# A change to a kernel

A Trainium2 kernel in raw Bass. Each change is traced through the code before it is run; then its result is given, and at the end why.

## The inputs

From the reference program:

~~~python
D_MODEL = 1024
BATCH = 1
SEQ = 512
DEPTH = 2
N_MIXERS = 2
HEAD_DIM = 128
N_MAIN_HEADS = 12
N_MEM_HEADS = 4
N_MEM = 256
INNER = (N_MAIN_HEADS + N_MEM_HEADS) * HEAD_DIM
MAIN_W = N_MAIN_HEADS * HEAD_DIM
MEM_W = N_MEM_HEADS * HEAD_DIM
RET_KEY_DIM = HEAD_DIM // 2
BLOCK_Q = 128
RET_CHUNK = 128
ROPE_BASE = 10000.0
EPS = 1e-6
NEG = -1e30
FOX_IN = 3 * MAIN_W + N_MAIN_HEADS + MEM_W + INNER
RET_IN = 2 * N_MAIN_HEADS * RET_KEY_DIM + MAIN_W + MEM_W + INNER
N_FOX = len(range(0, DEPTH, N_MIXERS))
N_RET = len(range(1, DEPTH, N_MIXERS))
DEPTH_2 = 1
GRID_W = 64
CTX_LEN = 256
D_HYENA = 512
D_GLA = D_MODEL - D_HYENA
GLA_HEADS = 4
GLA_DK = D_GLA // 2
GLA_DV = D_GLA
GLA_HEAD_DK = GLA_DK // GLA_HEADS
GLA_HEAD_DV = GLA_DV // GLA_HEADS
GATE_RANK = 16
GATE_NORMALIZER = 16.0
GLA_CHUNK = 64
SHORT_CONV = 3
FILTER_EMB = 33
FILTER_BANDS = (FILTER_EMB - 1) // 2
FILTER_HIDDEN = 64
FAST_DECAY_PCT = 0.3
SLOW_DECAY_PCT = 1.5
DECAY_TARGET = 1e-2
D_FF = 4 * D_MODEL
def setup_inputs(seed=0):
    out = dict(first_inputs(seed))
    for name, value in second_inputs(seed + 1).items():
        if name != "x":
            out[name + "_2"] = value
    return out
def setup_inputs(seed=0):
    import zlib
    import numpy as np
    out = dict(_drawn_inputs(seed))
    spreads = {}
    factors = {'mem_norm_g': 8.0,
     'ctx_2': 3.322,
     'c_ctx_2': 4.573,
     'conv_b_2': 4.389,
     'gk_w_fwd_2': 3.048,
     'gk_b_fwd_2': 8.0,
     'gk_w_bwd_2': 4.036,
     'gk_b_bwd_2': 8.0,
     'gla_norm_2': 8.0,
     'norm_mlp_2': 3.795}
    for name, (base, spread) in spreads.items():
        noise = np.random.default_rng([zlib.crc32(name.encode()), seed]).standard_normal(out[name].shape)
        drawn = base * np.exp(spread * noise) if base else spread * noise
        out[name] = __import__('jax').numpy.asarray(drawn.astype(out[name].dtype))
    for name, factor in factors.items():
        out[name] = (out[name] * factor).astype(out[name].dtype)
    return out
~~~

## The kernel

This version passes the check below. Parts that the changes do not touch are left out, as marked.

~~~python
import math
from contextlib import ExitStack
import numpy as np
import concourse.bass as bass
from concourse import mybir
ALU = mybir.AluOpType
ACT = mybir.ActivationFunctionType
AX = mybir.AxisListType
F32 = mybir.dt.float32
F32R = mybir.dt.float32r
BF16 = mybir.dt.bfloat16
U32 = mybir.dt.uint32
# ... lines 13 to 22 left out
for _n, _w in (("g0", 8), ("g1", 8), ("gm", 8), ("gf", 8), ("gmix", 8), ("gmlp", 8), ("gfin", 8),
               ("bada", 48), ("cw", 36), ("cb", 12), ("hb", 4), ("gn", 1), ("bf", 1), ("c", 8),
# ... lines 25 to 31 left out
class Line:
    def __init__(self, count):
        self.count, self.work, self.seen = count, [], {}
    def wait(self, *marks):
        for c, v in marks:
            if self.seen.get(c, 0) < v:
                self.seen[c] = v
                self.work.append((None, c.sem, v))
    def quiet(self, f, *a, after=(), **k):
        self.wait(*after)
        self.work.append((f, a, k, None, 0))
    def do(self, f, *a, after=(), **k):
        self.wait(*after)
        self.count.n += 1
        self.work.append((f, a, k, self.count.sem, 1))
        return (self.count, self.count.n)
    def dma(self, f, dst, src, count, after=()):
        self.wait(*after)
        count.n += 16
        self.work.append((f, (dst, src), {}, count.sem, 16))
        return (count, count.n)
    def replay(self, eng):
        for w in self.work:
            if w[0] is None:
                eng.wait_ge(w[1], w[2])
            else:
                i = w[0](*w[1], **w[2])
                if w[3] is not None:
                    i.then_inc(w[3], w[4])
class Tiles(list):
    def __init__(self):
        super().__init__()
        self.high = []
class Bank:
    def __init__(self, ap):
        self.ap, self.free = ap, ()
def weight_plan():
    plan = []
    def pair(w, k0, k1, cols):
        for k in range(k0, k1, 4):
# ... lines 72 to 78 stand in the diff
    pair("fox", 0, 8, (4620,))
# ... lines 80 to 99 stand in the diff
            ada(left.pop())
# ... lines 101 to 113 stand in the diff
    for cols in (512, 1024, 768, 1280, 0, 256, 2560, 1536):
        pair("in2", 0, 8, (cols,))
    plan.append(("g", "in2", 0, None))
    for cols in (1792, 2048, 2304, 2816):
        pair("in2", 0, 8, (cols,))
    for n in range(4):
        pair("out2", 0, 8, (256 * n,))
    def up(g):
        for n in range(4):
            pair("up", 0, 8, (1024 * g + 256 * n,))
    def down(g):
        for n in range(4):
            pair("down", 8 * g, 8 * g + 8, (256 * n,))
    up(0)
    for g in range(1, 4):
        up(g)
        down(g - 1)
    down(3)
    return plan
def program(nc, a, out):
    with ExitStack() as stack:
        build(nc, a, out, stack)
def build(nc, a, out, stack):
    V, S, G, PE, SP = nc.vector, nc.scalar, nc.gpsimd, nc.tensor, nc.sync
    sems = []
    def count(name):
        c = Count(stack.enter_context(nc.semaphore(name)))
        sems.append(c)
        return c
    def at(name, shape, kb, dt=F32, extra=0):
        return nc.alloc_sbuf_tensor_at(name, shape, dt, offset=BASE + int(kb * KB) + extra)
    pe, dve, act, pool, sp = (Line(count("s_" + n)) for n in ("pe", "dve", "act", "pool", "sp"))
    s_raw = [count("s_raw%d" % i) for i in range(NRAW)]
    s_x, s_par = [count("s_x%d" % i) for i in range(4)], count("s_par")
    s_mem = [count("s_mem%d" % i) for i in range(2)]
# ... lines 149 to 156 left out
    X = at("X", [128, 8, T], 44)
    HH = at("HH", [128, 8, T], 60, F32R)
    HL = at("HL", [128, 8, T], 76, F32R)
# ... lines 160 to 169 left out
    small = {}
    for n, w in (("eps", 8), ("sc", 8), ("scc", 8), ("mod", 48), ("modc", 16), ("gx", 8), ("gxc", 8), ("gx2", 8), ("gfx", 8),
                 ("mx", 8), ("nmx", 8), ("sum", 8), ("rs", 8), ("cq", 48), ("tq", 16)):
        small[n] = at(n, [128, w], 0, F32, int(o1))
        o1 += 4 * w
    assert o1 <= 167.5 * KB, o1
    eps, mod, modc = small["eps"], small["mod"], small["modc"]
    def P(name, i=0, n=1):
        o = PAR[name][0] + i
        return par[:, o:o + n]
    def copy(dst, src, after=()):
        return act.do(S.activation, dst, src, ACT.Copy, after=after)
    def copy_scaled(dst, src, scale, after=()):
        return act.do(S.activation, dst, src, ACT.Copy, scale=scale, after=after)
    def afn(dst, src, f, after=(), **k):
        return act.do(S.activation, dst, src, f, after=after, **k)
    def tt(dst, x, y, op, after=()):
        return dve.do(V.tensor_tensor, dst, x, y, op, after=after)
    def ts(dst, x, s1, s2, op0, op1=None, after=()):
        if op1 is None:
            return dve.do(V.tensor_scalar, dst, x, s1, None, op0, after=after)
        return dve.do(V.tensor_scalar, dst, x, s1, s2, op0, op1, after=after)
    def stt(dst, x, s, y, op0, op1, after=()):
        return dve.do(V.scalar_tensor_tensor, out=dst, in0=x, scalar=s, in1=y, op0=op0, op1=op1, after=after)
    def vcopy(dst, src, after=()):
        return dve.do(V.tensor_copy, dst, src, after=after)
    def mm(dst, w, x, start, stop, after=(), mark=False):
        f = pe.do if mark else pe.quiet
        return f(PE.matmul, dst, w, x, start=start, stop=stop, skip_group_check=True, after=after)
    def tr(dst, x, after=(), mark=False):
        f = pe.do if mark else pe.quiet
        return f(PE.transpose, dst, x, ident[:, :], after=after)
    bank = [Bank(psum[:, i, :]) for i in range(8)]
    lot = [0]
    def halves(t, h_dst, l_dst, after, bias=None):
        return low_half(t, h_dst, l_dst, high_half(t, h_dst, after, bias), after, bias)
    def high_half(t, h_dst, after, bias=None):
        if bias is None:
            return copy(h_dst, t, after=after)
        return afn(h_dst, t, ACT.Identity, bias=bias, after=after)
    def low_half(t, h_dst, l_dst, m, after, bias=None):
        if bias is not None:
            return stt(l_dst, t, bias, h_dst.bitcast(F32), ALU.add, ALU.subtract, after=[m, *after])
        lot[0] += 1
        if lot[0] % 3:
            return pool.do(G.tensor_tensor, l_dst, t, h_dst.bitcast(F32), ALU.subtract, after=[m, *after])
        return tt(l_dst, t, h_dst.bitcast(F32), ALU.subtract, after=[m, *after])
    plan = weight_plan()
    raw_free = [[] for _ in range(NRAW)]
    w_free = [[] for _ in range(NW)]
# ... lines 220 to 227 stand in the diff
        if i >= len(plan):
            return
# ... lines 230 to 254 stand in the diff
                m2 = ts(acc, raw[:, s, :], c[:, 0:1], None, ALU.mult, after=[m, *silu_c, *ada_free[w]])
            else:
                m2 = stt(acc, raw[:, s, :], c[:, k:k + 1], acc, ALU.mult, ALU.add, after=[m, ada_mark[w]])
# ... lines 258 to 267 stand in the diff
            return False
        st["split"] += 1
        s, m = i % NRAW, landed[i]
        kind = plan[i][0]
        if kind == "ada":
            ada(plan[i][1], plan[i][2], s, m)
            load_raw()
            return split_next()
        u = st["nsplit"]
# ... lines 277 to 283 stand in the diff
        raw_free[s] = [m2]
        ready[u] = m1, m2
        load_raw()
        return True
    def take():
        u = st["take"]
        st["take"] += 1
        while st["nsplit"] <= u + 2 and split_next():
            pass
        while later and later[0][0] <= u:
            later.pop(0)[1]()
        return u % NW, ready[u]
    def release(q, m):
        w_free[q] = [m]
    def features(xh, xl, kts, n, first, last, after, banks, slot=None, by_k=False):
        q, (mh, ml) = slot or take()
        w = [wh[:, q, :].rearrange("p (k n) -> p k n", k=4), wl[:, q, :].rearrange("p (k n) -> p k n", k=4)]
        halved = isinstance(after, Tiles)
        if by_k:
            for k in range(4):
                kk = kts[k]
                for nt in range(2):
                    b, wa, wb = banks[nt], w[0][:, k, 128 * nt:128 * nt + 128], w[1][:, k, 128 * nt:128 * nt + 128]
                    s0 = first and k == 0
                    mm(b.ap[:, 0:n], wa, xh[:, kk, 0:n], s0, False, after=[mh, after.high[kk], *(b.free if s0 else ())])
                    mm(b.ap[:, 0:n], wb, xh[:, kk, 0:n], False, False, after=[ml])
                for nt in range(2):
                    b, wa = banks[nt], w[0][:, k, 128 * nt:128 * nt + 128]
                    e = mm(b.ap[:, 0:n], wa, xl[:, kk, 0:n], False, last and k == 3, mark=(k == 3), after=[after[kk]])
                    b.done = e
        for nt in range(0 if by_k else 2):
            b = banks[nt]
            for k in range(4):
                wa = w[0][:, k, 128 * nt:128 * nt + 128]
                kk = kts[k]
                s0 = first and k == 0
                af = [mh, *([after.high[kk]] if halved else after)] + (list(b.free) if s0 else [])
# ... lines 321 to 328 left out
    def tokens(xh, xl, nt_tok, kh, after, banks, slot=None):
        q, m = slot or take()
        w = [wh[:, q, :].rearrange("p (k n) -> p k n", k=4), wl[:, q, :].rearrange("p (k n) -> p k n", k=4)]
        for t in range(nt_tok):
            b = banks[t // 2]
            o = b.ap[:, 256 * (t % 2):256 * (t % 2) + 256]
            for k in range(4):
                kk = 4 * kh + k
                s0 = kh == 0 and k == 0
                af = [*m, *([after[kk]] if isinstance(after, Tiles) else after)] + (list(b.free) if s0 else [])
# ... lines 339 to 344 left out
    def unit_f(xh, xl, n=T, after=(), banks=None, by_k=False, beside=None):
        banks = banks or bank[0:2]
        for kh in range(2):
            features(xh, xl, range(4 * kh, 4 * kh + 4), n, kh == 0, kh == 1, after, banks, by_k=by_k)
            if kh == 0 and beside:
                beside()
# ... lines 351 to 355 left out
    def take_128():
        q, m = take()
# ... lines 358 to 373 left out
    M = {}
# ... lines 375 to 380 left out
    def add_square(t, n, first, after, acc=None, scale=1.0, name="acc"):
# ... lines 382 to 386 left out
        else:
            m = tt(acc[:, 0:n], acc[:, 0:n], q[:, 0:n], ALU.add, after=[m, M[name]])
        tfree[i] = [m]
        M[name] = m
# ... lines 391 to 393 left out
    def rstd(src, after, n, dim, dst, dst_free, b):
        last = M.pop("last", None)
# ... lines 396 to 400 left out
        m = afn(dst, b.ap[:, 0:n], ACT.Ln, after=[e, M["eps"], *dst_free], scale=1.0 / dim, bias=eps[:, 0:1])
        b.free = [m]
        return e, afn(dst, dst, ACT.Exp, after=[m], scale=-0.5)
    def acc_rstd(n, free=(), b=bank[6]):
# ... lines 405 to 407 left out
    def normed(src, g, rm, n, xh, xl, after, bias=None, ks=range(8), before=None, scale=None):
        scale = scale or R
        ms, low = Tiles(), []
        def finish_low():
            i, *a = low.pop()
            if k < 2:
                lot[0] = 2
            ms.append(low_half(*a))
            tfree[i] = [ms[-1]]
        for k in ks:
# ... lines 418 to 420 left out
            b = None if bias is None else bias(k)
            mh = high_half(t[:, 0:n], xh[:, k, 0:n], [m, *after], b)
            ms.high.append(mh)
            if low:
                finish_low()
            low.append((i, t[:, 0:n], xh[:, k, 0:n], xl[:, k, 0:n], mh, [m, *after], b))
# ... lines 427 to 436 left out
    m_xs = [sp.dma(SP.dma_start, X[:, 2 * i:2 * i + 2, :], a["xT"][:, 2 * i:2 * i + 2, :], s_x[i]) for i in range(4)]
    for _ in range(2):
# ... lines 439 to 445 left out
    for _ in range(NRAW - 3):
        load_raw()
    m = dve.do(V.memset, eps[:, 0:1], 1e-6)
    M["eps"] = dve.do(V.memset, one, 1.0)
    def scaled_halves(src, g, k, xh, xl, ms, m_in, free=()):
        m = copy_scaled(xh[:, k, :], src[:, k, :], P(g, k), [m_in, m_par, *free])
        ms.high.append(m)
        ms.append(stt(xl[:, k, :], src[:, k, :], P(g, k), xh[:, k, :].bitcast(F32), ALU.mult, ALU.subtract, after=[m]))
    x_h, mem_h = Tiles(), Tiles()
    split_next()
    for k in range(8):
        scaled_halves(X, "g0", k, HH, HL, x_h, m_xs[k // 2])
    split_next()
    q, m, w = take_128()
    for k in range(8):
        add_square(X[:, k, :], T, k == 0, [m_xs[k // 2]])
    for k in range(8):
        scaled_halves(MX, "gm", k, MH, ML, mem_h, m_mem[k // 4])
    f_done = slot_128(q, m, w, HH, HL, T, x_h, bank[4])
    release(q, f_done)
    unit_f(HH, HL)
    for k in range(8):
        add_square(MX[:, k, :], 256, k == 0, [m_mem[k // 4]], ACC2, name="accm")
    rcol = small["tq"]
    def scales(acc, name, n, dst, c, b, b2, free=()):
# ... lines 471 to 476 left out
        m = afn(dst, b.ap[:, 0:n], ACT.Ln, after=[e, M["eps"], *free], scale=1.0 / 1024, bias=eps[:, 0:1])
        m2 = afn(rcol[:, c:c + w], b2.ap[:, 0:w], ACT.Ln, after=[e2], scale=1.0 / 1024, bias=eps[:, 0:1])
        b.free, b2.free = [m], [m2]
        return afn(dst, dst, ACT.Exp, after=[m], scale=-0.5), afn(rcol[:, c:c + w], rcol[:, c:c + w], ACT.Exp, after=[m2], scale=-0.5)
    M["kv", 0], M["kv", 1] = [], []
    def mem_keys(l, j, b, beside=None):
        for kh in range(2):
            q, (mh, ml) = take()
# ... lines 485 to 497 left out
            if kh == 0 and beside:
                beside()
        def keep():
# ... lines 501 to 503 left out
            M["kv", l].append(m)
        return keep
    def mem_values(l, j, b):
# ... lines 507 to 510 left out
        b.free = [m]
        M["kv", l].append(m)
# ... lines 513 to 519 left out
    mx, nmx, sm, rs = small["mx"], small["nmx"], small["sum"], small["rs"]
# ... lines 521 to 523 left out
    def gate_in(j, after, dst, r=None):
        i, t, tf = temp()
        if r is not None:
# ... lines 527 to 529 left out
            m = stt(dst, t[:, :], 1.0, dst, ALU.add, ALU.mult, after=[m2])
# ... lines 531 to 533 left out
        m = stt(dst, t[:, :], 1.0, bank[j].ap, ALU.add, ALU.mult, after=[m, *after])
        tfree[i] = [m]
        bank[j].free = [m]
        return m
    def store_v(after, r=None):
        es = []
        if r is not None:
            for t in range(4):
                es.append(copy_scaled(Vt[:, t, :], bank[t // 2].ap[:, 256 * (t % 2):256 * (t % 2) + 256], r[0][:, t:t + 1],
# ... lines 543 to 546 left out
        for t in range(2):
            dst, src = Vt[:, 2 * t:2 * t + 2, :], bank[t].ap.rearrange("p (t n) -> p t n", t=2)
            f = copy if t == 0 else vcopy
            es.append(f(dst, src, after=[bank[t].done, *after]))
# ... lines 551 to 563 left out
        b.free = [m]
# ... lines 565 to 568 left out
    def mem_scores(l, h):
        S4 = Sm.rearrange("p (i m) -> p i m", i=4)
        for i in range(4):
            b = bank[2 + i // 2]
            e = mm(b.ap[:, 256 * (i % 2):256 * (i % 2) + 256], Qt[:, h % 2, 128 * i:128 * i + 128], km[l][:, h, :],
                   i % 2 == 0, i % 2 == 1, after=[M["q", h % 2], *M["kv", l], *b.free], mark=True)
            if i % 2:
                m = dve.do(V.tensor_reduce, mx[:, i - 1:i + 1], b.ap.rearrange("p (i m) -> p i m", i=2), AX.X, ALU.max,
# ... lines 577 to 579 left out
        for i in range(4):
            b = bank[2 + i // 2]
            x = afn(S4[:, i, :], b.ap[:, 256 * (i % 2):256 * (i % 2) + 256], ACT.Exp, bias=nmx[:, i:i + 1],
# ... lines 583 to 586 left out
        m = dve.do(V.reciprocal, rs[:, 0:4], sm[:, 0:4], after=[x])
# ... lines 588 to 591 left out
    def mem_turn(h):
        S4 = Sm.rearrange("p (i m) -> p i m", i=4)
        for j in range(2):
            b = bank[(4, 7)[j]]
            for i in range(4):
                e = tr(b.ap[:, 128 * i:128 * i + 128], S4[:, i, 128 * j:128 * j + 128],
# ... lines 598 to 601 left out
    def mem_attend(l, h):
        b = bank[5]
        for j in range(2):
            e = mm(b.ap, vm[l][:, j, 128 * h:128 * h + 128], PT[:, T * j:T * j + T], j == 0, j == 1,
                   after=[M["pt", j], *M["kv", l], *b.free], mark=(j == 1))
        M["pt readers"] = [e]
        finish(12 + h, Zt[:, h % 2, :], [M["z", h % 2]], e, b)
    def project_out(l, steps):
        for n in range(4):
            for q, k in enumerate((12, 0, 4, 8)):
                deps = [M["oh", kk] for kk in range(k, k + 4)]
                features(OH, OL, range(k, k + 4), T, q == 0, q == 3, deps, bank[0:2])
                for f in steps.get((n, q), ()):
                    f()
            for j in range(2):
                t = 2 * n + j
                m = tt(X[:, t, :], X[:, t, :], bank[j].ap, ALU.add, after=[bank[j].done, m_xs[t // 2]])
                bank[j].free = [m]
                M["x", t] = m
                if l == 0:
                    scaled_halves(X, "g1", t, HH, HL, h1, m, [M["h read"]])
                else:
                    add_square(X[:, t, :], T, t == 0, [m, *M["pt readers"]])
            if l == 0:
                for t in (2 * n, 2 * n + 1):
                    add_square(X[:, t, :], T, t == 0, [M["x", t], *M["pt readers"]])
            for t in (2 * n, 2 * n + 1):
                m = M["x", t]
                if l == 1:
                    add_square(X[:, t, :], T, t == 0, [m, *M["pt readers"]], ACC2, P("gf", t), "acc2")
    def store_q(j, scale, after, r=None):
# ... lines 633 to 638 left out
        b.free = [M["q", j]]
# ... lines 640 to 649 left out
    bank[4].free = [m]
    m = afn(CB[:, :], CT[:, :], ACT.Abs, after=[m], bias=P("bf"))
    m2 = ts(CT[:, :], CT[:, :], P("bf"), 0.0, ALU.add, ALU.min, after=[m])
# ... lines 653 to 655 left out
    for n, d in (("c", small["sc"]), ("cc", small["scc"])):
        m1 = afn(d[:, :], P(n, 0, 8), ACT.Tanh, after=[m_par], scale=0.5)
        m1 = ts(d[:, :], d[:, :], 1.0, 0.5, ALU.add, ALU.mult, after=[m1])
        silu_c.append(tt(d[:, :], d[:, :], P(n, 0, 8), ALU.mult, after=[m1, m_par]))
    vcopy(identb[:, :], ident[:, :], after=[m_cst])
    M["bf"] = vcopy(maskb[:, :], maskf[:, :])
    unit_f(HH, HL)
    m = afn(CB[:, :], CB[:, :], ACT.Ln, after=[m], bias=one)
# ... lines 664 to 667 left out
    m = dve.do(V.tensor_tensor_scan, CT[:, :], ones[:, 0:1].to_broadcast([128, T]), CB[:, :], 0.0, ALU.mult, ALU.add,
# ... lines 669 to 677 left out
    unit_f(HH, HL)
# ... lines 679 to 685 left out
    unit_f(HH, HL)
# ... lines 687 to 693 left out
    for i in range(4):
        e = tr(bank[6].ap[:, 128 * i:128 * i + 128], CT[:, 128 * i:128 * i + 128],
               after=[M["ct"], *bank[6].free], mark=(i == 3))
    cq = small["cq"][:, :].rearrange("p (i h) -> p i h", i=4)
    M["cq"] = vcopy(cq, bank[6].ap.rearrange("p (i c) -> p i c", i=4)[:, :, 0:12], after=[e])
    bank[6].free = [M["cq"]]
# ... lines 700 to 707 left out
    def fox_scores(h):
        j = h % 2
        cb = M["cb"]
        done = {}
        for i in (3, 2, 0, 1):
            b, n = bank[BK_Q[i]], 128 * (i + 1)
            o = b.ap[:, OFF_Q[i]:OFF_Q[i] + n]
            mm(o, Qt[:, j, 128 * i:128 * i + 128], Kt[:, j, 0:n], i != 0, False,
               after=[M["q", j], M["k", j], *b.free])
            done[i] = mm(o[:, 128 * i:n], identb[:, :], maskb[:, :], False, True, after=[M["bf"]], mark=True)
        M["q read"] = M["k read"] = done[1]
        done[2] = done[0]
        free = {2: [], 3: [], 4: []}
        for i in (3, 2, 0, 1):
            b, n = bank[BK_Q[i]], 128 * (i + 1)
            s = Sc[:, OFF_S[i]:OFF_S[i] + n]
            m = stt(s, b.ap[:, OFF_Q[i]:OFF_Q[i] + n], cq[:, i, h:h + 1], CB[:, 0:n], ALU.add, ALU.add,
                    after=[done[i], cb, M["cq"], *M["s read"]])
            free[BK_Q[i]] = [m]
            mr = dve.do(V.tensor_reduce, mx[:, i:i + 1], s, AX.X, ALU.max, after=[m])
            mn = ts(nmx[:, i:i + 1], mx[:, i:i + 1], -1.0, None, ALU.mult, after=[mr, *M["nmx free"]])
            x = afn(s, s, ACT.Exp, bias=nmx[:, i:i + 1], accum_out=sm[:, i:i + 1], after=[mn, *M["sm free"]])
        for i in (2, 3, 4):
            bank[i].free = free[i]
        M["cb readers"] = [m]
        load_c(h + 1)
        M["nmx free"] = [x]
        m = dve.do(V.reciprocal, rs[:, 0:4], sm[:, 0:4], after=[x])
        M["sm free"] = [m]
        for i in (3, 2, 0, 1):
            s = Sc[:, OFF_S[i]:OFF_S[i] + 128 * (i + 1)]
            m2 = ts(s, s, rs[:, i:i + 1], None, ALU.mult, after=[m])
        M["s"] = m2
# ... lines 741 to 743 left out
    def fox_turn(h):
        for j in (0, 1, 3, 2):
            b, o = region(j)
            for i in range(j, 4):
                e = tr(o[:, 128 * (i - j):128 * (i - j) + 128], Sc[:, OFF_S[i] + 128 * j:OFF_S[i] + 128 * j + 128],
                       after=[M["s"], *b.free], mark=(i == 3))
            if j == 1:
                continue
            bb, n, o0, js = (bank[2], T, 0, [0]) if j == 0 else (bank[3], T, T, [1, 3]) if j == 3 else (bank[4], 256, 1024, [2])
            m = (copy, vcopy)[j == 3](PT[:, o0:o0 + n], bb.ap[:, 0:n], after=[e, *M["pt readers"]])
            for x in js:
                M["pt", x] = m
            bb.free = [m]
        M["s read"] = [e]
    def main_attend(h, b):
        attend(h, lambda j: Vt[:, j, 128 * (h % 2):128 * (h % 2) + 128], b)
        M["pt readers"] = [M["pt read"]]
    def fox_attend(h):
        main_attend(h, bank[5])
        finish(h, Zt[:, h % 2, :], [M["z", h % 2]], M["o", h], bank[5])
    for p in range(6):
        unit_f(HH, HL)
        for j in range(2):
            M["k", j] = tt(Kt[:, j, :], bank[j].ap, R[:, :], ALU.mult, after=[bank[j].done, *([M["k read"]] if p else [])])
            bank[j].free = [M["k", j]]
        if p:
            fox_turn(2 * p - 1)
        else:
            mem_turn(3)
        unit_f(HH, HL)
        for j in range(2):
            store_q(j, QSCALE, [M["q read"]], RX)
        if p:
            fox_attend(2 * p - 1)
        else:
            mem_attend(0, 3)
        fox_scores(2 * p)
# ... lines 781 to 796 stand in the diff
    QX, KX = at("QX", [128, T], C0 + 6), at("KX", [128, T], C0 + 16)
    QS, KS_ = at("QS", [128, T], C0 + 18), at("KSw", [128, T], C0 + 26)
    DT = [at("D%d" % i, [128, T], C0 + 34 + 2 * i) for i in range(2)]
    SQ = at("SQ", [128, T], C0 + 28)
    COS, SIN = at("COS", [128, T], 144), at("SIN", [128, T], 146)
    m_cos = sp.dma(SP.dma_start, COS[:, :], a["rot"][:, 0:T], s_c[1], after=[M["pe"]])
    m_cos = sp.dma(SP.dma_start, SIN[:, :], a["rot"][:, T:2 * T], s_c[1])
    d_free = [[M["pe"], M["x", 7]], [M["pe"], M["x", 7]]]
    M["d"] = {}
    def load_d(h):
        if h < 12:
            M["d"][h] = sp.dma(SP.dma_start, DT[h % 2][:, :], a["dec"][h], s_d[h % 2], after=d_free[h % 2])
    def ret_scale():
        M["rx"], M["rx col"] = scales(ACC, "acc", T, RS[:, :], 2, bank[6], bank[7], [M["pe"]])
    pe_done = [M["pe"]]
    unit_f(HH, HL, T, h1, by_k=True, beside=ret_scale)
    RX, RXC = (RS[:, :], M["rx"]), (rcol[:, 2:6], M["rx col"])
    for j in range(2):
        store_q(j, QSCALE, pe_done, RX)
    mem_scores(1, 0)
    unit_f(HH, HL)
    for j in range(2):
        M["z", j] = gate_in(j, pe_done, Zt[:, j, :], RX)
    M["cos"] = tt(COS[:, :], COS[:, :], RS[:, :], ALU.mult, after=[m_cos, M["rx"]])
    M["sin"] = tt(SIN[:, :], SIN[:, :], RS[:, :], ALU.mult)
    mem_turn(0)
    mem_scores(1, 1)
    mem_attend(1, 0)
    unit_f(HH, HL)
    for j in range(2):
        store_q(j, QSCALE, [M["q read"]], RX)
    mem_turn(1)
    mem_scores(1, 2)
    mem_attend(1, 1)
    unit_f(HH, HL)
# ... lines 832 to 841 left out
        bank[0].free = [M["qx"]]
    def rotate(p):
# ... lines 844 to 846 left out
        bank[1].free = [mk]
# ... lines 848 to 856 left out
        M["q"] = tt(QR[:, :], t[:, :], QS[:, :], ALU.add, after=[m1, m2, M["sk read"], M["acc free"][0]])
# ... lines 858 to 862 left out
        M["k"] = tt(KR[:, :], t[:, :], KS_[:, :], ALU.add, after=[m1, m2])
# ... lines 864 to 893 left out
    def ret_attend(h):
        b = bank[(5, 7)[h % 2]]
        for j in range(4):
            n = T - 128 * j
            e = mm(b.ap[:, 128 * j:T], Vt[:, j, 128 * (h % 2):128 * (h % 2) + 128], PT2[h % 2][:, OFF[j]:OFF[j] + n],
                   j == 0, j == 3, after=[M["pt", j, h % 2], *M["v"], *b.free], mark=(j == 3))
        M["o", h] = M["v read"] = e
        M["pt readers", h % 2] = M["pt readers"] = [e]
    def ret_square(h):
        b = bank[(5, 7)[h % 2]]
        M["sq"] = afn(SQ[:, :], b.ap, ACT.Square, after=[M["o", h], *M.get("sq free", [M["pe"]])])
    def ret_rstd(h):
        e, M["rn"] = rstd(SQ[:, :], [M["sq"]], T, 128, R[:, :], M["R free"], bank[6])
        M["sq free"] = [e]
    def ret_norm(h):
        m = M["rn"]
        m = tt(R[:, :], R[:, :], Zt[:, h % 2, :], ALU.mult, after=[m, M["z", h % 2]])
        finish(h, R[:, :], [m], m, bank[(5, 7)[h % 2]])
        M["R free"] = [M["z read"]]
    def even_norm(p):
        ret_rstd(2 * p)
        ret_norm(2 * p)
    for p in range(6):
        unit_f(HH, HL, beside=(lambda: even_norm(p - 1)) if p else None)
        if p:
            ret_attend(2 * p - 1)
            keep_q()
        else:
            keep_q()
            mem_turn(3)
            mem_attend(1, 3)
        rotate(p)
        if p:
            ret_square(2 * p - 1)
        unit_t(HH, HL)
        store_v([M["v read"]], RXC)
        if p:
            ret_rstd(2 * p - 1)
        else:
            M["pt readers", 0] = M["pt readers", 1] = M["pt readers"]
        ret_scores(p)
        if p:
            ret_norm(2 * p - 1)
        unit_f(HH, HL)
        for j in range(2):
# ... lines 939 to 945 stand in the diff
    FA, FZ, DEL = at("FA", [128, T], C0 + 26), at("FZ", [128, T], C0 + 34), at("DEL", [128, T], C0 + 36)
    A1 = at("A1", [128, T], C0 + 16)
    loads = [M["pt", 2, 1], M["sk read"], M["k"]]
    sp.dma(SP.dma_start, FW[:, :, :], a["fw"], s_c[2], after=loads)
    m_f = sp.dma(SP.dma_start, FZ[:, :], a["fz"][:, 0:T], s_c[2])
    m_del = sp.dma(SP.dma_start, DEL[:, :], a["fz"][:, T:2 * T], s_c[3])
    def load_fo():
        fs["fo"] = sp.dma(SP.dma_start, FO[:, :], a["fo"], s_d[0], after=[M["v read"]])
    fs = {"src": FZ, "m": m_f, "hp": []}
    W = FZ
    def filter_layer(l):
        e = mm(bank[2].ap, FW[:, l, :], fs["src"][:, :], True, True, after=[fs["m"], *bank[2].free], mark=True)
        m = ts(FH[:, :], bank[2].ap, P("fb", l), P("fr"), ALU.add, ALU.mult, after=[e, *loads])
        bank[2].free = [m]
        m2 = ts(FA[:, :], FH[:, :], 0.5 / math.pi, MAGIC, ALU.mult, ALU.add, after=[m])
        m2 = ts(FA[:, :], FA[:, :], MAGIC, None, ALU.subtract, after=[m2])
        m = stt(FH[:, :], FA[:, :], -TWO_PI_HI, FH[:, :], ALU.mult, ALU.add, after=[m2])
        m = stt(FH[:, :], FA[:, :], -TWO_PI_LO, FH[:, :], ALU.mult, ALU.add, after=[m])
        m = ts(FH[:, :], FH[:, :], PI_BELOW, -PI_BELOW, ALU.min, ALU.max, after=[m])
        fs["m"] = afn(FH[:, :], FH[:, :], ACT.Sin, after=[m])
        fs["src"], fs["w"] = FH, [e]
    def filter_taps(t):
        es = [mm(bank[2 + d].ap, FH[:, 128 * t:128 * t + 128], FO[:, T * d:T * d + T], True, True,
                 after=[fs["m"], fs["fo"], *bank[2 + d].free], mark=True) for d in range(2)]
        m_w = afn(W[:, :], DEL[:, :], ACT.Exp, after=[m_del, *fs["w"]], scale=P("nt", t))
        m0 = tt(FA[:, :], bank[2].ap, W[:, :], ALU.mult, after=[es[0], m_w, *fs["hp"][-1:]])
        m1 = tt(A1[:, :], bank[3].ap, W[:, :], ALU.mult, after=[es[1], m_w])
        bank[2].free, bank[3].free = [m0], [m1]
        fs["w"] = [m1]
        if t == 0:
            m1 = dve.do(V.memset, A1[0:1, :], 0.0, after=[m1])
        tt(UR[:, t, :], FA[:, :], A1[:, :], ALU.add, after=[m1, m0, M["v read"], M["z read"]])
        m = tt(US[:, t, :], FA[:, :], A1[:, :], ALU.subtract)
        for d, y in enumerate((FA, A1)):
            i, q, tf = temp()
            m = afn(q[:, :], y[:, :], ACT.Square, after=[m1, m0, *tf])
            if t == 0 and d == 0:
                m = vcopy(EN[:, :], q[:, :], after=[m])
            else:
                m = tt(EN[:, :], EN[:, :], q[:, :], ALU.add, after=[m, M["en"]])
            M["en"] = m
            tfree[i] = [m]
        fs["hp"].append(m)
    chs = small["tq"][:, 0:4]
    def filter_norm():
        for c in range(4):
            e = mm(bank[4].ap[:, c:c + 1], EN[:, 128 * c:128 * c + 128], ones[:, 0:1], c == 0, c == 3,
                   after=[M["en"], *bank[4].free], mark=(c == 3))
        m = afn(chs, bank[4].ap[:, 0:4], ACT.Ln, after=[e], bias=eps[:, 0:1])
        bank[4].free = [m]
# ... lines 996 to 1002 stand in the diff
        steps[at_step] = [lambda i=i: filter_taps(i)]
    project_out(1, steps)
    m_hp, en_read = fs["hp"], fs["en"]
    PEL = bank[1].done
    FT, IT = at("FT", [128, 4, 2, 256], 124), at("IT", [128, 2, 2, T], 132)
    KS = at("KS", [128, 8, T], 140)
    UT = at("UT", [128, 4, T], 156)
    UK = at("UK", [128, 4, T], C0 + 16)
    X1 = at("X1", [128, 2, T], C0 + 26)
    m_ft = sp.dma(SP.dma_start, FT[:, :, :, :], a["dft"], s_c[4], after=[PEL])
    m_it = sp.dma(SP.dma_start, IT[:, :, :, :], a["idft"], s_c[8])
    gx, gxc, gx2, gfx = small["gx"], small["gxc"], small["gx2"], small["gfx"]
    m_gx = stt(gx[:, :], mod[:, 8:16], 1.0, P("gmix", 0, 8), ALU.add, ALU.mult, after=ada_done)
    stt(gx2[:, :], mod[:, 32:40], 1.0, P("gmlp", 0, 8), ALU.add, ALU.mult)
    tt(gfx[:, :], gx[:, :], P("gf", 0, 8), ALU.mult, after=[m_gx])
    M["gx"] = stt(gxc[:, :], modc[:, 8:16], 1.0, P("gmix", 0, 8), ALU.add, ALU.mult)
    e2 = mm(bank[7].ap, ones[:, :], ACC2[:, :], True, True, after=[M["acc2"], *bank[7].free], mark=True)
    rm = acc_rstd(T)
    i, t, tf = temp()
    m = tt(t[:, :], R[:, :], R[:, :], ALU.mult, after=[rm, *tf])
    m = tt(t[:, :], bank[7].ap, t[:, :], ALU.mult, after=[m, e2])
    bank[7].free, tfree[i] = [m], [m]
    R2 = at("R2", [128, T], C0 + 20)
    m = afn(R2[:, :], t[:, :], ACT.Ln, after=[m], scale=1.0 / 1024, bias=eps[:, 0:1])
    tfree[i] = [m]
    m = afn(R2[:, :], R2[:, :], ACT.Exp, after=[m], scale=-0.5)
    rm2 = tt(R2[:, :], R2[:, :], R[:, :], ALU.mult, after=[m])
    x_done = M["x", 7]
    def phases(x_cos, x_sin, ft, after, banks):
        es = []
        for n, (x, cs, k0) in enumerate(((x_cos, 0, 0), (x_cos, 0, 2), (x_sin, 1, 0), (x_sin, 1, 2))):
            b = banks[n]
            for k in (k0, k0 + 1):
                e = mm(b.ap, FT[:, k, cs, 128 * ft:128 * ft + 128], x[:, k, :], k == k0, k == k0 + 1,
                       after=[m_ft, *after, *b.free], mark=(k == k0 + 1))
            es.append(e)
# ... lines 1039 to 1046 left out
    def beside(k):
# ... lines 1048 to 1050 left out
    x_h = normed(X, lambda k: gfx[:, k:k + 1], rm2, T, HH, HL, [PEL, M["gx"]], lambda k: mod[:, k:k + 1],
                 before=beside, scale=R2)
# ... lines 1053 to 1057 left out
    bank[4].free = [M["k", 0, 2]]
    k_done = e
    for k in range(8):
        M["x", k] = stt(X[:, k, :], X[:, k, :], P("gf", k), R[:, :], ALU.mult, ALU.mult, after=[rm, x_done, r2_read])
    M["R free"] = [M["x", 7]]
    def conv(j, c, dst, after):
        b3, d3 = (v.rearrange("p (r w) -> p r w", w=64) for v in (bank[j].ap, dst))
        m = afn(dst, bank[j].ap, ACT.Identity, after=[bank[j].done, *after], scale=P("cw", 12 + c), bias=P("cb", c))
        m = stt(d3[:, :, 1:64], b3[:, :, 0:63], P("cw", c), d3[:, :, 1:64], ALU.mult, ALU.add, after=[m])
        m = stt(d3[:, :, 0:63], b3[:, :, 1:64], P("cw", 24 + c), d3[:, :, 0:63], ALU.mult, ALU.add, after=[m])
        bank[j].free = [m]
        return m
    X0 = at("X0", [128, 4, T], 100)
    def turn_u(c, m):
        b = bank[2 + c]
        for k in range(4):
            ut = UT[:, c, :].rearrange("p (n two) -> p two n", two=2)[:, k // 2, 128 * (k % 2):128 * (k % 2) + 128]
            e = tr(b.ap[:, 128 * k:128 * k + 128], ut, after=[m, *b.free], mark=(k == 3))
        M["uk", c] = (copy, vcopy)[c % 2](UK[:, :, 128 * c:128 * c + 128], b.ap.rearrange("p (k q) -> p k q", k=4),
                                          after=[e, k_done, r2_read])
        b.free = [M["uk", c]]
    x0, turns, x1_read = [], [], []
    for half in range(2):
        o = 2 - 2 * half
        unit_f(HH, HL, T, x_h, bank[o:o + 2])
# ... lines 1083 to 1087 left out
        unit_f(HH, HL)
        for j in range(2):
# ... lines 1090 to 1094 left out
            turns.append(lambda c=c, m=m: turn_u(c, m))
        x1_read = [m]
    unit_f(HH, HL)
# ... lines 1098 to 1104 left out
    def times(b, k, after, dst=None):
# ... lines 1106 to 1111 left out
    def product(ft, banks, es):
# ... lines 1113 to 1115 left out
        for n, op, parts in ((2, ALU.add, ((ec, kez), (ez, kec), (oc, koz), (oz, koc))),
                             (3, ALU.add, ((ec, koz), (ez, koc), (oc, kez), (oz, kec))),
# ... lines 1118 to 1120 left out
            _, _, m0 = times(parts[0][0][0], parts[0][1], [parts[0][0][1], *ks, k_done], y)
            n1, t1, m1 = times(parts[1][0][0], parts[1][1], [parts[1][0][1]])
            if n % 2:
                m0 = pool.do(G.tensor_tensor, y, y, t1, ALU.add, after=[m0, m1, *pool_seen])
                pool_seen[:] = [m0]
            else:
                m0 = tt(y, y, t1, ALU.add, after=[m0, m1])
# ... lines 1128 to 1133 left out
            m3 = tt(t2, t2, t3, ALU.add, after=[m2, m3])
            if ft == 0 and n == 1:
                m3 = M["y", 0, 3] = vcopy(Y[0:1, 3, :], t2[0:1, :], after=[m3, M["y", 0, 3]])
            if ft == 0 and n < 2:
                m3 = dve.do(V.memset, t2[0:1, :], 0.0, after=[m3])
            tm_free[n3] = [m3]
            m = pool.do(G.tensor_tensor, y, y, t2, op, after=[m3, m0])
# ... lines 1141 to 1147 left out
    unit_f(HH, HL)
# ... lines 1149 to 1152 left out
    unit_f(HH, HL, banks=og_banks)
# ... lines 1154 to 1157 left out
    for c in range(4):
# ... lines 1159 to 1166 left out
        inverse.append(e)
    def hyena_out(c):
# ... lines 1169 to 1172 left out
        b.free = [m]
        m = stt(t[:, :], UT[:, c, :], P("hb", c), t[:, :], ALU.mult, ALU.add, after=[m])
# ... lines 1175 to 1179 left out
    CH, CL = at("CH", [128, 8, 256], 124, F32R), at("CL", [128, 8, 256], 132, F32R)
# ... lines 1181 to 1192 left out
    features(HH, HL, range(0, 4), T, True, False, (), bank[0:2])
    split_next()
    c_h = normed(CX, lambda k: gxc[:, k:k + 1], rm, 256, CH, CL, [inv_done, M["gx"]], lambda k: modc[:, k:k + 1])
    cx_read = M["R free"][0]
    features(HH, HL, range(4, 8), T, False, True, (), bank[0:2])
    for j in range(2):
        m = act.do(S.activation, qT[:, j, :], bank[j].ap, ACT.Copy, scale=0.125, after=[bank[j].done, cx_read])
        bank[j].free = [m]
# ... lines 1201 to 1209 left out
    slot_128(q, m, w, HH, HL, T, (), bank[4])
# ... lines 1211 to 1213 left out
    bank[4].free = [m]
    g1 = dve.do(V.memset, GR[32:33, :], 1.0, after=[m])
    m = copy(GC[:, :], bank[5].ap[:, 0:256], after=[e])
    bank[5].free = [m]
    g2 = dve.do(V.memset, GC[32:33, :], 1.0, after=[m])
    def log_gates(b, src, t0, d, dst, ready):
# ... lines 1220 to 1225 left out
        m = afn(t[:, :], t[:, :], ACT.Ln, after=[m], bias=one)
        m = stt(dst, b.ap, 0.0, t[:, :], ALU.min, ALU.subtract, after=[m, *wide])
        tfree[i] = [m]
        b.free = [m]
# ... lines 1230 to 1234 left out
    def both(kh, fm, b_ctx):
        q, m = take()
        if fm:
            features(HH, HL, range(4 * kh, 4 * kh + 4), T, kh == 0, kh == 1, (), bank[0:2], (q, m))
        else:
            tokens(HH, HL, 4, kh, (), bank[0:2], (q, m))
        _, _, e = tokens(CH, CL, 2, kh, c_h, [b_ctx], (q, m))
# ... lines 1242 to 1246 left out
        bank[j].free = [M["kT", j]]
    M["kc"] = copy(KC[:, :, :], bank[4].ap.rearrange("p (t n) -> p t n", t=2), after=[bank[4].done, *wide])
    bank[4].free = [M["kc"]]
    both_gates(0)
    for half in range(2):
# ... lines 1252 to 1259 left out
        bank[4].free = [M["vc", half]]
        if half == 0:
            both_gates(1)
        if half == 0:
            for j in range(2):
                b = bank[5 + j]
                for k in range(4):
                    e = tr(b.ap[:, 128 * k:128 * k + 128], kT[:, j, 128 * k:128 * k + 128],
# ... lines 1268 to 1272 left out
    unit_f(HH, HL)
# ... lines 1274 to 1282 left out
    EM = [at("EM%d" % n, [128, T], o) for n, o in enumerate((89, 160, 162))]
# ... lines 1284 to 1287 left out
    for d in range(2):
        for x in (KE[d][0][64:128, :, :], KE[d][1][0:64, :, :]):
            zd = pool.do(G.memset, x, 0.0, after=[h_dead, zd])
        ke_free[d] = [zd]
    for d in range(2):
        for x in (QG[d][0][64:128, :], QG[d][1][0:64, :]):
            zd = pool.do(G.memset, x, 0.0, after=[zd])
        qg_free[d] = [zd]
    for d in range(2):
        zd = pool.do(G.memset, AT[d][:, :], 0.0, after=[zd])
# ... lines 1298 to 1313 left out
        b.free = [m]
# ... lines 1315 to 1317 left out
    def gla_scale(i, d):
# ... lines 1319 to 1321 left out
        M["qk", d] = pool.do(G.tensor_tensor, KI[d][:, :], kT[:, i, :], x[:, :], ALU.mult,
# ... lines 1323 to 1332 left out
        b.free = [m2]
# ... lines 1334 to 1337 left out
    def gla_context(i, d):
# ... lines 1339 to 1341 left out
        for n, (t, mk, s) in enumerate(seq):
# ... lines 1343 to 1347 left out
        b.free = [m]
# ... lines 1349 to 1356 left out
        b.free = [M["ss", d]]
    def gla_step(i, d, n):
# ... lines 1359 to 1363 left out
        M["ss", d] = stt(SS[d][:, n + 1, :], SS[d][:, n, :], EP[d][:, last:last + 1], b.ap[:, 0:256],
                         ALU.mult, ALU.add, after=[e, M["ss", d], M["ep", d]])
        b.free = [M["ss", d]]
    def gla_scores(h):
        for d in range(2):
# ... lines 1369 to 1374 left out
            m = dve.do(V.copy_predicated, AT[d][:, :].rearrange("p (t n) -> p t n", t=4), mask,
# ... lines 1376 to 1398 left out
    def gla_norm(i, h):
# ... lines 1400 to 1403 left out
        m = stt(R[:, :], R[:, :], P("gn"), OG[:, head, :], ALU.mult, ALU.mult, after=[m, M["og", head]])
        it, t, tf = temp()
        m = stt(t[:, :], b.ap, 0.5, R[:, :], ALU.mult, ALU.mult, after=[m, *tf])
        b.free = [m]
# ... lines 1408 to 1442 left out
    for n in range(4):
# ... lines 1444 to 1446 left out
        for j in range(2):
            t = 2 * n + j
            m = stt(X[:, t, :], bank[j].ap, mod[:, 16 + t:17 + t], X[:, t, :], ALU.mult, ALU.add, after=[bank[j].done])
            bank[j].free = [m]
            M["x", t] = m
            if t == 7:
                last_square(X[:, t, :], [m])
            else:
                add_square(X[:, t, :], T, t == 0, [m, *(M["acc free"] if t == 0 else ())])
    y_dead = bank[1].done
    rm = acc_rstd(T)
    x_h = normed(X, lambda k: gx2[:, k:k + 1], rm, T, HH, HL, [M["x", 7], y_dead], lambda k: mod[:, 24 + k:25 + k])
# ... lines 1459 to 1461 left out
    def up(g):
        for n in range(4):
            unit_f(HH, HL, T, x_h)
# ... lines 1465 to 1472 left out
    def down(g):
        for n in range(4):
# ... lines 1475 to 1477 left out
            for j in range(2):
                t = 2 * n + j
                m = stt(X[:, t, :], bank[j].ap, mod[:, 40 + t:41 + t], X[:, t, :], ALU.mult, ALU.add,
# ... lines 1481 to 1483 left out
                if g == 3 and t == 7:
                    last_square(X[:, t, :], [m])
                elif g == 3:
                    add_square(X[:, t, :], T, t == 0, [m, *(M["acc free"] if t == 0 else ())])
# ... lines 1488 to 1494 left out
    for k in range(8):
        m = stt(X[:, k, :], X[:, k, :], P("gfin", k), R[:, :], ALU.mult, ALU.mult, after=[rm, M["x", 7]])
        stored = sp.dma(SP.dma_start, out[:, k, :], X[:, k, :], s_out, after=[m])
    sp.wait(stored)
    with nc.Block() as block:
        @block.tensor
        def _(eng):
            pe.replay(eng)
        @block.vector
        def _(eng):
            dve.replay(eng)
        @block.scalar
        def _(eng):
            act.replay(eng)
        @block.gpsimd
        def _(eng):
            pool.replay(eng)
        @block.sync
        def _(eng):
# ... lines 1514 to 1551 left out
def layout(x):
# ... lines 1553 to 1564 left out
    for k, v in (("g0", n["norm_g"][0]), ("g1", n["norm_g"][1]), ("gm", n["mem_norm_g"]), ("gf", n["final_norm_g"]),
                 ("gmix", n["norm_mix_2"][0]), ("gmlp", n["norm_mlp_2"][0]), ("gfin", n["norm_final_2"]),
                 ("bada", n["b_ada_2"][0]), ("cb", n["conv_b_2"][0]), ("hb", n["hyena_bias_2"][0]),
# ... lines 1568 to 1583 left out
    for i, (kind, w, k, cols) in enumerate(plan):
# ... lines 1585 to 1588 left out
        elif kind == "ada":
# ... lines 1590 to 1619 left out
~~~

## The check

Each version is built for the chip and then run in the instruction-level simulator with its race detector on. The run must end, and the outputs must be finite and agree with the reference within bounds. A version can fail by a data race, a semaphore race, a deadlock, NaN or inf, wrong values, a read of memory that it has not written, or a refusal by the build. The simulator fills memory that was never written with NaN and refuses most reads of bytes that still belong to an earlier tile.

## Change 1, to the kernel above

~~~diff
--- before.py
+++ after.py
@@ -72,7 +72,7 @@
             plan.append(("w", w, k, cols))
     def ada(i):
         plan.append(("ada", i // 8, i % 8, None))
-    left = list(range(47, -1, -1))
+    left = [8 * g + k for g in (2, 3, 4, 5, 0, 1) for k in range(8)][::-1]
     def kv(l, j):
         pair("kv%d" % l, 0, 8, (256 * j,))
     plan.append(("f", "fox", 0, None))
@@ -80,20 +80,14 @@
     kv(0, 0)
     kv(0, 1)
     pair("fox", 0, 8, (5132 + 1536,))
-    for l, j in ((0, 2), (0, 3), (1, 0)):
-        kv(l, j)
-        ada(left.pop())
+    kv(0, 2)
+    kv(0, 3)
+    kv(1, 0)
     pair("fox", 0, 8, (4876,))
-    ada(left.pop())
-    ada(left.pop())
-    for l, j in ((1, 1), (1, 2)):
-        kv(l, j)
-        ada(left.pop())
+    kv(1, 1)
+    kv(1, 2)
     pair("fox", 0, 8, (5132 + 1792,))
-    ada(left.pop())
-    ada(left.pop())
     kv(1, 3)
-    ada(left.pop())
     for p in range(6):
         for cols in (1536 + 256 * p, 256 * p, 3072 + 256 * p, 5132 + 256 * p):
             pair("fox", 0, 8, (cols,))
@@ -101,13 +95,16 @@
     for n in range(4):
         for k in (12, 0, 4, 8):
             pair("out0", k, k + 4, (256 * n,))
-            if left:
+            if k % 8 == 0:
                 ada(left.pop())
     for cols in [3072, 3584 + 1536, 3328, 3584 + 1792]:
         pair("ret", 0, 8, (cols,))
     for p in range(6):
         for cols in ((128 * p, 768 + 128 * p), (1536 + 256 * p,), (3584 + 256 * p,)):
             pair("ret", 0, 8, cols)
+            for _ in range(2):
+                if left:
+                    ada(left.pop())
     for n in range(4):
         for k in (12, 0, 4, 8):
             pair("out1", k, k + 4, (256 * n,))
@@ -220,8 +217,8 @@
     landed, ready = {}, {}
     st = {"split": 0, "raw": 0, "take": 0, "nsplit": 0}
     later = []
-    ada_acc = [at("ada%d" % i, [128, 1024], o) for i, o in enumerate((140, 144, 201.5, 104))]
-    ada_mark, ada_free = [None] * 4, [[], [], [], []]
+    ada_acc = [at("ada%d" % i, [128, 1024], o) for i, o in enumerate((140, 201.5, 100, 104, 108, 112))]
+    ada_mark, ada_free = [None] * 6, [[] for _ in range(6)]
     silu_c = []
     def load_raw():
         i = st["raw"]
@@ -230,25 +227,22 @@
         st["raw"] += 1
         s = i % NRAW
         landed[i] = sp.dma(SP.dma_start, raw[:, s, :], a["wst"][i], s_raw[s], after=raw_free[s])
-    def ada_reduce(which, dst, bias):
+    def ada_reduce(which, dst, bias, h):
         def go():
-            m = ada_mark[which]
-            b = [bank[6], bank[7]]
-            for h in range(2):
-                for j in range(4):
-                    k = tr(b[h].ap[:, 128 * j:128 * j + 128], ada_acc[which][:, 512 * h + 128 * j:512 * h + 128 * j + 128],
-                           after=[m, *b[h].free], mark=(j == 3))
-                r = dve.do(V.tensor_reduce, dst[:, 4 * h:4 * h + 4],
-                           b[h].ap.rearrange("p (j q) -> p j q", j=4), AX.X, ALU.add, after=[k])
-                b[h].free = [r]
+            b = bank[6]
+            for j in range(4):
+                k = tr(b.ap[:, 128 * j:128 * j + 128], ada_acc[which][:, 512 * h + 128 * j:512 * h + 128 * j + 128],
+                       after=[ada_mark[which], *b.free], mark=(j == 3))
+            r = dve.do(V.tensor_reduce, dst[:, 4 * h:4 * h + 4],
+                       b.ap.rearrange("p (j q) -> p j q", j=4), AX.X, ALU.add, after=[k])
+            b.free = [r]
             ada_free[which] = [k]
-            ada_done.append(tt(dst, dst, bias, ALU.add, after=[r]))
+            if h:
+                ada_done.append(tt(dst, dst, bias, ALU.add, after=[r]))
         return go
     ada_done = []
     def ada(g, k, s, m):
-        targets = [((0, 2, 0, 2, 2, 2)[g], small["sc"])] + ([((1, 3)[g], small["scc"])] if g < 2 else [])
-        while k == 0 and g > 3 and later:
-            later.pop(0)[1]()
+        targets = [((2, 4, 0, 1, 0, 1)[g], small["sc"])] + ([((3, 5)[g], small["scc"])] if g < 2 else [])
         for w, c in targets:
             acc = ada_acc[w][:, :]
             if k == 0:
@@ -258,10 +252,10 @@
             ada_mark[w] = m2
         raw_free[s] = [m2]
         if k == 7:
-            at_u = st["take"] + 4
-            later.append((at_u, ada_reduce(targets[0][0], mod[:, 8 * g:8 * g + 8], P("bada", 8 * g, 8))))
-            if g < 2:
-                later.append((at_u + 1, ada_reduce(targets[1][0], modc[:, 8 * g:8 * g + 8], P("bada", 8 * g, 8))))
+            for i, (w, _) in enumerate(targets):
+                d = (mod, modc)[i][:, 8 * g:8 * g + 8]
+                for h in range(2):
+                    later.append((st["take"] + 4 + 2 * i + h, ada_reduce(w, d, P("bada", 8 * g, 8), h)))
     def split_next():
         i = st["split"]
         if i >= len(plan):
@@ -277,7 +271,7 @@
         st["nsplit"] += 1
         q = u % NW
         m1 = copy(wh[:, q, :], raw[:, s, :], after=[m, *w_free[q]])
-        if u < 9:
+        if u < 73:
             m2 = tt(wl[:, q, :], raw[:, s, :], wh[:, q, :].bitcast(F32), ALU.subtract, after=[m1, *w_free[q]])
         else:
             m2 = pool.do(G.tensor_tensor, wl[:, q, :], raw[:, s, :], wh[:, q, :].bitcast(F32), ALU.subtract, after=[m1])
@@ -781,16 +775,19 @@
         unit_t(HH, HL)
         store_v([M["v read"]] if p else M["kv", 1], RXC)
         fox_turn(2 * p)
-        unit_f(HH, HL)
+        unit_f(HH, HL, beside=(lambda: fox_scores(11)) if p == 5 else None)
         for j in range(2):
             M["z", j] = gate_in(j, [M["z read"]], Zt[:, j, :], RX)
         fox_attend(2 * p)
-        fox_scores(2 * p + 1)
+        if p < 5:
+            fox_scores(2 * p + 1)
     M["h read"] = bank[1].done
     h1 = Tiles()
     project_out(0, {(0, 0): [lambda: fox_turn(11)], (0, 1): [lambda: fox_attend(11)]})
     M["R free"] = [M["v read"], M["z", 1]]
     M["pe"] = bank[1].done
+    for i in range(2, 6):
+        ada_free[i] = [M["pe"]]
     RS = at("RS", [128, T], C0 + 2)
     QR, KR = at("QR", [128, T], C0), at("KR", [128, T], C0 + 4)
     PT2 = [PT, at("PTodd", [128, 1280], 156)]
@@ -939,7 +936,6 @@
             M["z", j] = gate_in(j, [M["z read"]], Zt[:, j, :], RX)
         ret_attend(2 * p)
         ret_square(2 * p)
-    even_norm(5)
     UR, US = at("UR", [128, 4, T], C0), at("US", [128, 4, T], C0 + 8)
     FW = at("FW", [128, 3, 128], C0 + 18)
     FO, FH, EN = at("FO", [128, 1024], 156), at("FH", [128, T], 160), at("EN", [128, T], 162)
@@ -996,7 +992,7 @@
         m = afn(chs, chs, ACT.Exp, after=[m], scale=-0.5)
         M["chs"] = ts(chs, chs, 4.0 / 1024.0, None, ALU.mult, after=[m])
         fs["en"] = e
-    steps = {(0, 0): [lambda: ret_attend(11), lambda: ret_square(11)], (0, 1): [lambda: ret_rstd(11), lambda: ret_norm(11), load_fo], (3, 1): [filter_norm]}
+    steps = {(0, 0): [lambda: even_norm(5), lambda: ret_attend(11), lambda: ret_square(11)], (0, 1): [lambda: ret_rstd(11), lambda: ret_norm(11), load_fo], (3, 1): [filter_norm]}
     for i, at_step in enumerate(((1, 0), (1, 1), (1, 2))):
         steps[at_step] = [lambda i=i: filter_layer(i)]
     for i, at_step in enumerate(((2, 0), (2, 1), (2, 2), (3, 0))):
~~~

### Trace

1. Hunks in order.
- `left` now pops groups g = 2,3,4,5,0,1, eight k each.
- The ada entries among the kv pairs go. The out0 loop emits one only when `k % 8 == 0`. The ret loop emits up to two per cols.
- `ada_acc` becomes six 4 KB tiles at 140, 201.5, 100, 104, 108, 112. `ada_free` and `ada_mark` have six entries.
- `ada_reduce` does one half h per call, through bank 6 alone.
- The targets tuple is now `(2, 4, 0, 1, 0, 1)[g]`, with `(3, 5)[g]` for the context. The early flush of `later` for g > 3 goes.
- The `later` times become take+4+2i+h.
- The low weight half is made on DVE for u < 73 instead of u < 9.
- `fox_scores(11)` moves beside the last fox gate unit. `ada_free[2..5]` gets `M["pe"]`.
- `even_norm(5)` moves into step (0,0) of the second projection.

2. Does the plan still emit 48 ada entries? The kept line after the hunk, `ada(left.pop())` at twelve spaces, sits inside `for cols` of the six fox passes, so it gives 24. The old count was 10 + 24 + 14 = 48. The new one has 24 in fox, k = 0 and 8 over four n for 8 in out0, and 16 in ret under `if left`. That is 48, so every group gets its eight k.

3. Which group falls where? Four entries per fox pass: g2 in p = 0,1, g3 in p = 2,3, g4 in p = 4,5. Group 5 is in out0. Groups 0 and 1 fill the first eight cols of ret (p = 0, 1 and two of p = 2). Splitting runs about three units ahead, which moves this by less than one pass.

4. Reduction of one half. Four `tr` write bank 6, the last one is marked, and `tensor_reduce` waits for k and sets `b.free = [r]`. With h = 0 then h = 1, the final `tt` waits for the later DVE count, which covers both reduces. Bank 7 is no longer touched. Four fp32 transposes of 128 columns fill exactly 2 KiB. `ada_mark[which]` is read when `go` runs: could the next group on the same accumulator have replaced it? Same-accumulator groups are g2/g4 and g3/g5, with eight entries of another group between, about sixteen units, against a delay of about five. The reduction is traced well before, and `ada_free[which] = [k]` is then in place for the k == 0 write. That closes reuse between ada groups, and nothing more.

5. What else owns the bytes of the accumulators? The declarations at lines 160 to 169 are left out, so the map comes from printed lines. X is 44 to 60, HH 60 to 76, HL 76 to 92. OH and OL are indexed by head 0 to 15 with T = 512 fp32-sized columns, 2 KB a head, 32 KB each and 64 KB together. UT is at 156, small tiles end below 167.5, and the printed tiles of the C0 group span 38 KB. The visible room for 64 KB is 92 to 156. This agrees with FT at 124, IT at 132 and KS at 140, which come into use after `PEL`, the last read of OH/OL, and with X0 at 100. Under that map, 140 to 144 holds heads 8 and 9 of the upper tile, and 100 to 116 holds heads 4 to 11 of the lower one.

6. Test the map against the former tuple `(0, 2, 0, 2, 2, 2)`. Group 2 on accumulator 0 (at 140) had fox entries 6 to 13, ending early in p = 3, with its reduction in the last unit of p = 3. Head 8 is first finished in p = 4. Groups 3, 4 and 5 all shared 201.5 even though a forced flush of `later` was then needed, as would be expected if 140 were no longer usable. The accumulator at 104 (heads 6, 7) ended in p = 1, before p = 3. All of this agrees with step 5.

7. New tiles 100 to 116. Group 0 first writes after the first ret pair of p = 0, and `ada_free[i] = [M["pe"]]` orders that behind the last read of OH/OL by out0. Group 0 (heads 4 to 7) is reduced around the end of p = 1, and head 4 is finished by `even_norm(2)` in p = 3. Group 1 (heads 8 to 11) is reduced near p = 2 or 3, and head 8 comes in p = 5. These places are kept apart by the schedule.

8. Accumulator 0 with g4. The tuple gives `(2, 4, 0, 1, 0, 1)[4]` = 0, at 140 to 144. By step 3 its k = 0..3 fall in p = 4 and k = 4..7 in p = 5. The first writes `ts(acc, raw, c[:, 0:1], ..., after=[m, *silu_c, *ada_free[0]])`, later ones `stt(acc, ..., acc, after=[m, ada_mark[w]])`. In the middle, p = 4 runs `fox_attend(8)` near its end, whose `finish(8, ...)` makes both halves of head 8, and p = 5 runs `fox_attend(9)`, then `fox_attend(10)`. Head 8 lies at 140 to 142 and head 9 at 142 to 144.

9. Does any wait separate these? The accumulation waits name the raw load, `silu_c`, `ada_free` and `ada_mark`, none of them the completion of a finish. The body of `finish` is left out, but its printed calls carry no `ada_mark` or `ada_free`. Low halves go to Pool two times in three through `lot`, the accumulation is on DVE, and high halves are on ACT. The k = 4..7 updates then overwrite head data that out0 reads after `M["oh", 8]`. Values would be corrupted too, but the unordered accesses come first.

10. Accumulator 1 at 201.5. Group 5's last entry follows out0 unit 15, is traced at the take of unit 14, and its reductions run at ret units 3 and 4. If C0 is 167.5, DT lies there. `load_d` waits for `M["pe"]`, and its first call is in left-out lines. SP also waits on raw slots, which indirectly wait on PE releases, so this stays open and is weaker than step 8.

11. The u < 73 change. The DVE form waits `m1` and `w_free`, with operands in SBUF; legal. A raw slot is freed by m2, which follows m1.

12. `fox_scores(11)` moved. `fox_turn(10)` is traced before, so `M["s read"]` covers Sc. Banks 2, 3 and 4 carry free marks. `unit_f` uses banks 0 and 1. `Qt[:, 1]` and `Kt[:, 1]` for head 11 are written earlier in p = 5. `fox_attend(10)` reads PT and Vt, which scores do not touch.

13. `even_norm(5)` moved. It runs after quarter q = 0, which needs only heads 12 to 15. Head 10 is needed at q = 3. It precedes `ret_attend(11)`, and SQ and R carry `sq free` and `R free`. The UR/US writes come in steps (2,0) onward.

14. Weighing: the plan, the reduction, the moved steps and the tiles at 100 to 116 hold. The fault expected first is g4's accumulator at 140 meeting the head 8 and 9 halves in fox passes 4 and 5, with nothing ordering the two; a data race, with wrong values behind it. The reservation is that the OH/OL offsets are inferred, not printed.

Verdict before the run: it fails with a data race (chance of passing: 24 in 100).

### Result

The version failed with a data race.

~~~text
RaceCondition: Single-core race (core 0)
READ(ada0_81) without proper synchronization with prior op WRITE(OL_56) which is Pool instruction #14, but this READ is only synchronized with Pool instructions through #13.
Prior Instruction I-13022 :  PL TensorTensor wait:S[s_dve]>=410 out=[dt.float32r@OL_56_set+4096:[[8192, 128], [1, 512]]] in=[dt.float32@T2_88_set:[[512, 128], [1, 512]], dt.float32@OH_55_set+4096:[[8192, 128], [1, 512]]] op=AluOpType.subtract  update:S[s_pool]++1
Current Instruction I-9584 : DVE TensorScalarPtr wait:S[s_raw2]>=288 out=[dt.float32@ada0_81_set:[[1024, 128], [1, 1024]]] in=[dt.float32@raw_49_set+2048:[[5120, 128], [1, 1024]], dt.float32@sc_67_set+4:[[8, 128], [1, 1]], dt.float32@ada0_81_set:[[1024, 128], [1, 1024]]] op0=AluOpType.mult reverse0=False op1=AluOpType.add reverse1=False apply_transpose=False is_tensor_scalar_addr=False is_scalar_tensor_tensor=True is_tensor_tensor_scan=False negate_second_output=False  update:S[s_dve]++1
~~~

## Trying a fix

Step 8 found it: `OL_56_set+4096` in rows of 8192 is head 8's low half, Pool #14; `sc_67_set+4` is group 4's k = 4 on `ada0_81`. Group 4 needs 201.5, with the dropped flush. Step 10's DT reuse gets a wait too.

~~~diff
--- before.py
+++ after.py
@@ -243,5 +243,7 @@
     ada_done = []
     def ada(g, k, s, m):
-        targets = [((2, 4, 0, 1, 0, 1)[g], small["sc"])] + ([((3, 5)[g], small["scc"])] if g < 2 else [])
+        targets = [((2, 4, 0, 1, 1, 1)[g], small["sc"])] + ([((3, 5)[g], small["scc"])] if g < 2 else [])
+        while k == 0 and g > 3 and later:
+            later.pop(0)[1]()
         for w, c in targets:
             acc = ada_acc[w][:, :]
@@ -803,5 +805,5 @@
     def load_d(h):
         if h < 12:
-            M["d"][h] = sp.dma(SP.dma_start, DT[h % 2][:, :], a["dec"][h], s_d[h % 2], after=d_free[h % 2])
+            M["d"][h] = sp.dma(SP.dma_start, DT[h % 2][:, :], a["dec"][h], s_d[h % 2], after=[*d_free[h % 2], *ada_free[1]])
     def ret_scale():
         M["rx"], M["rx col"] = scales(ACC, "acc", T, RS[:, :], 2, bank[6], bank[7], [M["pe"]])
~~~

Group 4 leaves the head bytes. The flush traces both halves of group 3 before group 4's first write, and of group 4 before group 5's, so `ada_free[1]` holds the last transpose. All waits name marks already traced, so no deadlock is expected. Group 2 is reduced before head 8. Remaining risk: left-out users of bank 6 in the retention passes, where reductions now run, and the moved steps, none yet reached by the check. Chance of passing: 77 in 100.

The patched version passed the check.

The run confirms that the race is gone with group 4 at 201.5 and the flush restored; the patched version was not run on a chip. It cures the fault, but groups 4 and 5 again start behind the pending reductions. The wait in `load_d` was not tested alone and no message names DT: "Step 10's DT reuse" rests on an offset of C0 that is left out, so that wait may be more order than needed.

## Why change 1 failed

The rule comes from the message: an access must be synchronized with another engine's earlier write of the same bytes. Group 4's updates of the accumulator carry only a raw load, `silu_c`, `ada_free` and `ada_mark`, and none of these covers Pool instruction #14, which writes head 8's low half. Before the change, program order kept the tile at 140 safe: the transposes that reduce group 2 stood in TensorE's queue before the matmuls that make head 8. A chip would be harmed: live head data and a live partial sum share bytes.

The trace in hindsight. Steps 3, 5, 8 and 9 decided it: the pass numbers, the address map and the missing wait. Steps 5 to 8 rested on offsets of OH and OL that are left out; the result settles that head 8 of OL shares bytes with the tile at 140, while the place of OH stays inferred. Step 9 also leaned on the unseen body of `finish`, and the Pool write of the low half is now shown. The doubt of step 10, group 5 at 201.5 beside DT, stays open for the failing version: the patched version keeps group 5 there but adds a wait to `load_d`, so its pass does not tell whether the older waits were enough.

To carry over. When scratch accumulators are reassigned inside storage that a later phase fills piece by piece, date each group's first write and last reduction against the first write of the piece at that address, and look for waits that order the two, directly or through other engines.
